# A change to a kernel

A Trainium2 kernel in raw Bass. Each change is traced through the code before it is run; then its result is given, and at the end why.

## The inputs

From the reference program:

~~~python
D_MODEL = 2048
BATCH = 1
SEQ = 256
DEPTH = 2
BRANCH_W = D_MODEL // 2
N_BRANCH = 4
CHUNK = 64
EPS = 1e-6
GDN_HEADS = 8
GDN_DK = BRANCH_W // GDN_HEADS
GDN_CONV = 4
GDN_QKV = 3 * BRANCH_W
HGRN_HEADS = 8
HGRN_DK = BRANCH_W // HGRN_HEADS
S5_GROUP = 16
S5_GROUPS = BRANCH_W // S5_GROUP
S5_STATE = 64
RET_HEADS = 8
RET_DK = BRANCH_W // RET_HEADS
ROPE_BASE = 10000.0
MAX_START = 4096
GATE_COLS = N_BRANCH * D_MODEL
SPLIT_SIZES = (GDN_QKV, GDN_HEADS, GDN_HEADS, BRANCH_W,
               BRANCH_W, BRANCH_W, BRANCH_W, BRANCH_W,
               BRANCH_W, BRANCH_W,
               BRANCH_W, BRANCH_W, BRANCH_W, BRANCH_W,
               GATE_COLS)
N_IN = sum(SPLIT_SIZES)
kernel_name = 'hybrid_gdn_hgrn2_s5_retention_gated_merge'
~~~

The reference program's inputs, by name, type and shape:

~~~text
x: float32 [1, 256, 2048]
positions: int32 [1, 256]
norm_w: float32 [2, 2048]
w_in: float32 [2, 2048, 22544]
gdn_conv_w: float32 [2, 3072, 4]
gdn_a_log: float32 [2, 8]
gdn_dt_bias: float32 [2, 8]
gdn_norm_w: float32 [2, 128]
hgrn_lb_logits: float32 [2, 1024]
hgrn_norm_w: float32 [2, 128]
s5_lambda_re: float32 [2, 64, 64]
s5_lambda_im: float32 [2, 64, 64]
s5_log_dt: float32 [2, 64]
s5_b_re: float32 [2, 64, 64, 16]
s5_b_im: float32 [2, 64, 64, 16]
s5_c_re: float32 [2, 64, 16, 64]
s5_c_im: float32 [2, 64, 16, 64]
s5_d: float32 [2, 1024]
s5_glu_w: float32 [2, 1024, 1024]
s5_glu_b: float32 [2, 1024]
w_branch: float32 [2, 4, 1024, 2048]
w_out: float32 [2, 2048, 2048]
final_norm_w: float32 [2048]
~~~

## The kernel

This version passes the check below. Parts that the changes do not touch are left out, as marked.

~~~python
import math
from contextlib import ExitStack
import numpy as np
import concourse.bass as bass
from concourse import mybir
P = 128
D_MODEL, SEQ, DEPTH = 2048, 256, 2
BRANCH_W = D_MODEL // 2
UNITS = BRANCH_W // P
KT = D_MODEL // P
KB = BRANCH_W // P
EPS = 1e-6
# ... lines 13 to 16 left out
ST = 4
# ... lines 18 to 26 left out
(GAB, GZ, HQ, HF, HI, HG, SU, SZ, RQ, RK, RV, RG, GATES) = (
    OFF[1], OFF[3], OFF[4], OFF[5], OFF[6], OFF[7], OFF[8], OFF[9], OFF[10], OFF[11], OFF[12], OFF[13], OFF[14])
BLOCKS = (SU, GK, GQ, HF, HQ, GV, RQ, RK, RG, SZ)
(B_SU, B_GK, B_GQ, B_HF, B_HQ, B_GV, B_RQ, B_RK, B_RG, B_SZ) = range(10)
JOINT = (HI, RV, GZ, HG)
JOINT0, JOINTS = 12, KT // 2
NB = len(BLOCKS) + 2
HALF = 8
# ... lines 35 to 40 stand in the diff
STEPS = CHUNKS * N_BRANCH
GATE_SLOTS = KT // 2
BRANCH_SLOTS = KB // 2
GLU_SLOT0 = GATE_SLOTS
OUT_SLOT0 = KB + STEPS * (GATE_SLOTS + BRANCH_SLOTS)
POST_SLOTS = OUT_SLOT0 + CHUNKS * GATE_SLOTS
RAW_USES = UNITS * USES + POST_SLOTS // RING
SPLITS = RAW_USES * RING
# ... lines 49 to 51 left out
def gate_slot(q):
    return 0 if q == 0 else KB + q * (GATE_SLOTS + BRANCH_SLOTS)
def branch_slot(q):
    return gate_slot(q) + GATE_SLOTS + (KB if q == 0 else 0)
def block_slot(b):
    return 2 * b + (JOINTS if 2 * b >= JOINT0 else 0)
def block_read(b):
# ... lines 59 to 64 stand in the diff
SIN_TURN = 6.283185
MAGIC = 12582912.0
C1, C2 = 6.28125, 1.9352436065673828e-3
C3 = TWO_PI - C1 - C2
V_NORM, V_LB0, V_LB1, V_S5D, V_GLUB, V_GNW, V_HNW = 0, 16, 24, 32, 40, 48, 49
V_ROWS = 50
(C_NGC0, C_SUF0, C_NGC1, C_GC0, C_GC1, C_BETA0, C_BETA1) = range(7)
# ... lines 72 to 91 left out
    ahead = (np.arange(SEQ)[None, :] - i[:, None])[:, None, :]
# ... lines 93 to 111 left out
def trunk_kernel(nc, A, out):
# ... lines 113 to 116 left out
    with ctx:
# ... lines 118 to 121 left out
        def sem(name):
            return ctx.enter_context(nc.semaphore(name))
# ... lines 124 to 133 left out
        h_hi, h_lo = sb("h_hi", [P, KT, SEQ], f32r), sb("h_lo", [P, KT, SEQ], f32r)
        raw_w = [sb(f"raw_w{s}", [P, HALF, P]) for s in range(RING)]
        w_hi = [sb(f"w_hi{s}", [P, HALF, P], f32r) for s in range(RING)]
        w_lo = [sb(f"w_lo{s}", [P, HALF, P], f32r) for s in range(RING)]
# ... lines 138 to 145 left out
        ident, upto, neg_upto, after, mask_dt, mask_ds = (sq[:, a, :] for a in range(6))
# ... lines 147 to 166 left out
        w_ab = sb("w_ab", [P, KT * 2 * UNITS])
        w_abp = sb("w_abp", [P, 2 * KT * 2 * UNITS + P - 2 * UNITS], f32r)
# ... lines 169 to 250 left out
        PJ = [bank("PJ0"), bank("PJ1")]
# ... lines 252 to 254 left out
        x_banks = (GA, HA, SA, SB, RA, PJ[1])
        gate_banks = ((SB, HA), (PJ[0], PJ[1]))
        branch_banks = ((GA, GB), (SA, RA))
        turn_banks = (SB, HA, GA, GB)
        out_banks = ((PJ[0], PJ[1]), (SA, RA))
        squares_in, consts_in, x_in, pos_in, x_out = (
            sem("squares_in"), sem("consts_in"), sem("x_in"), sem("pos_in"), sem("x_out"))
        s5_in, s5_act, s5_dve = sem("s5_in"), sem("s5_act"), sem("s5_dve")
        vec_in, ab_in, params_in, params_used = sem("vec_in"), sem("ab_in"), sem("params_in"), sem("params_used")
# ... lines 264 to 269 stand in the diff
        bc_in, bc_used, bc_padded = sem("bc_in"), sem("bc_used"), sem("bc_padded")
        vec_rowsT, vec_ready = sem("vec_rowsT"), sem("vec_ready")
        s5_rows_ready, s5_rowsT, s5_par_ready = sem("s5_rows_ready"), sem("s5_rowsT"), sem("s5_par_ready")
        x_scaled, x_half, x_summed, x_weighed, final_ready, final_act, final_w_in = (
            sem("x_scaled"), sem("x_half"), sem("x_summed"), sem("x_weighed"), sem("final_ready"), sem("final_act"),
            sem("final_w_in"))
        diag_ready, sq_ready, ms_ready, rms_ready, h_ready = (
# ... lines 277 to 297 left out
        joint_half, joint_staged = sem("joint_half"), sem("joint_staged")
# ... lines 299 to 316 left out
        def _(sp):
            sp.dma_start(x_tok[:, 1, :], XV[:, 1, :]).then_inc(x_in, 16)
            sp.dma_start(sq[:, :, :], A["c_squares"]).then_inc(squares_in, 16)
            for l in range(DEPTH):
                r0 = l * RAW_USES
                def load(i, base, source):
                    sp.wait_ge(raw_used[i % RING], base + (i // RING + 1))
                    sp.dma_start(raw_w[i % RING][:, :, :], source.rearrange("l p k n -> (l p) k n")).then_inc(
                        raw_full[i % RING], 16)
                def load_joint(i, base, u):
                    sp.wait_ge(raw_used[i % RING], base + (i // RING + 1))
                    k0 = 2 * (i - JOINT0)
                    wide_w = raw_w[i % RING][:, :, :].rearrange("p (k t) n -> p k t n", t=len(JOINT))
                    for t, off in enumerate(JOINT):
                        sp.dma_start(wide_w[:, :, t, :], W[ds(l, 1), :, k0:k0 + 2, ds(u * P + off, P)].rearrange(
                            "l p k n -> (l p) k n")).then_inc(raw_full[i % RING], 16)
                for u in range(UNITS):
                    base = r0 + u * USES
                    for i in range(HALVES):
                        if l == 0 and u == 0 and i == RING - 1:
                            for name, dst in (("c_masks", masks), ("c_cmask", cmask)):
                                sp.dma_start(dst[:, :, :], A[name]).then_inc(consts_in, 16)
                            for name, dst in (("c_cols", ccols), ("c_steps", steps), ("c_lsel", lsel)):
# ... lines 340 to 345 stand in the diff
                        b = i // 2 if i < JOINT0 else (i - JOINTS) // 2
                        k0 = (i % 2) * HALF
                        load(i, base, W[ds(l, 1), :, k0:k0 + HALF, ds(u * P + BLOCKS[b], P)])
                post = r0 + UNITS * USES
                def load_wide(i, source):
                    sp.wait_ge(raw_used[i % RING], post + (i // RING + 1))
                    sp.dma_start(raw_w[i % RING][:, :, :].rearrange("p k n -> p (k n)").rearrange(
                        "p (k n) -> p k n", n=WIDE), source.rearrange("l p k n -> (l p) k n")).then_inc(
                        raw_full[i % RING], 16)
                for q in range(STEPS):
                    c, m = q // N_BRANCH, MERGE_ORDER[q % N_BRANCH]
                    n0 = GATES + m * D_MODEL + c * WIDE
                    for i in range(GATE_SLOTS):
                        load_wide(gate_slot(q) + i, W[ds(l, 1), :, 2 * i:2 * i + 2, n0:n0 + WIDE])
# ... lines 360 to 362 left out
                    for i in range(BRANCH_SLOTS):
                        load_wide(branch_slot(q) + i, WB[ds(l, 1), m, :, 2 * i:2 * i + 2, c * WIDE:(c + 1) * WIDE])
                for c in range(CHUNKS):
                    for i in range(GATE_SLOTS):
                        load_wide(OUT_SLOT0 + c * GATE_SLOTS + i,
                                  WO[ds(l, 1), :, 2 * i:2 * i + 2, c * WIDE:(c + 1) * WIDE])
            sp.wait_ge(mixed, DEPTH * STEPS)
            sp.dma_start(final_w, A["final_norm_w"].unsqueeze(0).to_broadcast([P, D_MODEL])).then_inc(final_w_in, 16)
            for c, ready in ((2, final_ready), (0, final_act), (3, final_ready), (1, final_act)):
                sp.wait_ge(ready, 1 if c in (2, 0) else 2)
                n = slice(c * WIDE, (c + 1) * WIDE)
                sp.dma_start(OV[:, :, n], x_tok[:, :, n]).then_inc(x_out, 16)
            sp.wait_ge(x_out, 16 * CHUNKS)
        @block.gpsimd
        def _(pool):
            pool.sem_inc(pj_read, 2)
            pool.sem_inc(split_used, RING)
# ... lines 380 to 385 stand in the diff
                pool.wait_ge(bc_used, n1)
                for a, name in enumerate(("s5_b_re", "s5_b_im")):
                    for j in range(ST):
                        pool.dma_start(b_raw[:, a, j, :], A[name][ds(l, 1), ds(u * (2 * ST) + 2 * j, 2), :, :]
                                       .rearrange("l g p c -> (l g p) c")).then_inc(bc_in, 16)
                for a, name in enumerate(("s5_c_re", "s5_c_im")):
                    pool.dma_start(c_raw[:, a, :], A[name][ds(l, 1), ds(u * (2 * ST), 2 * ST), :, :].rearrange(
# ... lines 393 to 395 left out
                scale = [s5_par[:, 2 + a, ds(n * ST, ST)].unsqueeze(2).to_broadcast([P, ST, S5_GROUP])
                         for a in range(2)]
                for a, (b, m) in enumerate(((0, 0), (1, 1), (0, 1), (1, 0))):
                    nc.gpsimd.tensor_tensor(b_t[:, a], b_raw[:, b], scale[m], ALU.mult)
# ... lines 400 to 406 left out
                for g in range(2):
# ... lines 408 to 410 left out
                    nc.gpsimd.tensor_tensor(bview[rows_g, 1, :, g, :], b_t[rows_g, 2], b_t[rows_g, 3],
                                            ALU.add)
                pool.drain().then_inc(bc_padded, 1)
            for l in range(DEPTH):
# ... lines 415 to 426 left out
                pool.dma_start(w_ab[:, :].rearrange("p (k n) -> p k n", k=KT),
# ... lines 428 to 439 left out
                    pool.wait_ge(consts_in, 16 * 5)
                    s5_matrices(0)
                for u in range(UNITS):
                    n1 = l * UNITS + u + 1
                    pool.wait_ge(dec_raised, n1)
                    nc.gpsimd.tensor_tensor(dec_t[:, 0:3:2, :], dec_t[:, 0:3:2, :],
                                            upto.unsqueeze(1).to_broadcast([P, 2, P]), ALU.mult).then_inc(dec_masked, 1)
# ... lines 447 to 459 stand in the diff
                        nc.gpsimd.tensor_tensor(ms[:, 2:4], ms[:, 2:4], mhalf[:, 0:2], ALU.pow)
                        pool.drain()
                        return nc.gpsimd.tensor_scalar(ms[:, 2:4], ms[:, 2:4], math.sqrt(P), 1.0, ALU.mult, ALU.mult)
                    pool.wait_ge(h_ms_ready, n1)
                    inverse_root(h_ms).then_inc(h_rs_ready, 1)
                    pool.wait_ge(g_ms_ready, n1)
                    inverse_root(g_ms)
# ... lines 467 to 475 left out
        def _(act):
# ... lines 477 to 481 left out
            def square_x(c, a):
                return A_(gate_s[:, a, :], x_tok[:, a, c * WIDE:(c + 1) * WIDE], ACT.Square,
                          accum_out=x_sq[:, c, a:a + 1])
            act.wait_ge(x_in, 16 * 2)
            for c in range(CHUNKS):
                square_x(c, 0)
                act.drain()
# ... lines 489 to 497 stand in the diff
                sl, rl = l * SPLITS, l * RAW_USES
                if l == 0:
                    split_hi(0, sl, rl, 0)
                    act.wait_ge(s5_dve, 1)
                    A_(s5_rows[:, 0, :], lam_t[:, 0, :], ACT.Exp)
                    A_(lam_t[:, 2, :], lam_t[:, 0, :], ACT.Tanh, scale=0.5)
                for i in range(KT // 2):
                    if l == 0 and i == 4:
                        split_hi(1, sl, rl, 0)
                    act.wait_ge(x_scaled, l * (KT // 2) + i + 1)
                    for j in range(2):
                        k = 2 * i + j
                        last = A_(h_hi[:, k, :], x_banks[i % XBANKS][:, j * SEQ:(j + 1) * SEQ], ACT.Copy,
                                  scale=vec[:, V_NORM + k:V_NORM + k + 1])
                    last.then_inc(h_hi_ready, 1)
                act.wait_ge(ab_in, 16 * l1)
                A_(w_abp[:, 0:KT * 2 * UNITS], w_ab[:, :], ACT.Copy).then_inc(ab_hi, 1)
                if l == 0:
                    act.wait_ge(s5_dve, 2)
                    A_(lam_t[:, 3, :], s5_rows[:, 1, :], ACT.Sin, scale=SIN_TURN)
                    A_(lam_t[:, 4, :], s5_rows[:, 1, :], ACT.Sin, scale=SIN_TURN / 2).then_inc(s5_act, 1)
                    split_hi(2, sl, rl, 0)
                    split_hi(3, sl, rl, 0)
                def phases(n):
                    for j in range(ST):
                        A_(s5_re[:, j, :], steps[:, :], ACT.Copy, scale=s5_par[:, 1, n * ST + j:n * ST + j + 1])
                    act.drain()
                    A_(s5_im, s5_re, ACT.Copy, bias=MAGIC).then_inc(phase_rounded, 1)
                def sines(n):
                    act.wait_ge(phase_ready, n + 1)
                    A_(s5_sin, s5_re, ACT.Sin, scale=-SIN_TURN)
                    A_(s5_cos, s5_re, ACT.Sin, scale=SIN_TURN / 2)
                    act.drain()
                def cosines():
                    A_(s5_cos, s5_cos, ACT.Square, scale=math.sqrt(2.0))
                    act.drain()
                    A_(s5_cos, s5_cos, ACT.Copy, scale=-1.0, bias=1.0).then_inc(sincos_ready, 1)
                def gate_logits():
                    act.wait_ge(ab_projected, l1)
                    A_(abT, RA[0:2 * UNITS, 0:SEQ], ACT.Copy).then_inc(ab_staged, 1)
                def gate_exps():
                    act.wait_ge(dve_p, l1)
                    A_(lb_t[:, 0:2, :], lb_t[:, 0:2, :], ACT.Exp)
                    A_(gate_t[:, 0], ab[:, :, 0:UNITS], ACT.Exp, scale=-1.0)
                    A_(gate_t[:, 2], gate_t[:, 2], ACT.Exp, scale=-1.0)
# ... lines 543 to 546 left out
                def rope_sines():
                    act.wait_ge(rope_ready, 1)
                    A_(rope_sin[:, :], rms, ACT.Sin, scale=SIN_TURN)
                    A_(rope_cos[:, :], rms, ACT.Sin, scale=SIN_TURN / 2)
                    act.drain()
                    A_(rope_cos[:, :], rope_cos[:, :], ACT.Square, scale=math.sqrt(2.0))
                    act.drain().then_inc(rope_done, 1)
                def delta_finish(v):
                    act.wait_ge(ga_w, (l * UNITS + v + 1) * GA_N)
                    A_(yT[:, 0, v, :], GA[:, 0:SEQ], ACT.Copy, scale=vec[:, V_GNW:V_GNW + 1]).then_inc(ga_r, 1)
                def spread_gates(v):
                    for a in range(2):
                        A_(g_later[:, a, :], after, ACT.Copy, scale=gate_g[:, a, ds(v, 1)])
                    A_(g_bc, ones[:, :], ACT.Copy, scale=gate_g[:, 1, ds(v, 1)])
                    act.drain().then_inc(spread_ready, 1)
                for u in range(UNITS):
                    n = l * UNITS + u
                    n1 = n + 1
                    s0, r0 = sl + u * HALVES, rl + u * USES
                    ga0, gb0 = n * GA_N, n * GB_N
                    ha0, sa0, cv0 = n * HA_N, n * SA_N, n * 3
                    def projected(b):
# ... lines 569 to 575 stand in the diff
                        A_(dec_t[:, 1, :], GB[:, 2 * P:3 * P], ACT.Exp, bias=unit_cols[:, u, C_SUF0:C_SUF0 + 1]).then_inc(gb_r, 1)
                    def decays_s():
                        act.wait_ge(gb_w, gb0 + 2)
                        A_(dec_s[:, :, :], GB[:, 0:2 * P].rearrange("p (a n) -> p a n", a=2), ACT.Exp).then_inc(gb_r, 1)
                    def stage_conv(b, m):
                        src = projected(b)
                        A_(conv_in[m][:, CONV - 1:], src, ACT.Copy)
                        A_((gk, gq, gv)[m], src, ACT.Copy, scale=tap(m, CONV - 1)).then_inc(pj_read, 1)
# ... lines 584 to 594 left out
                    def square_sums(src, ms, scale):
                        for a in range(2):
                            last = A_(junk[:, a, :], src[:, a * P:(a + 1) * P], ACT.Square,
                                      scale=scale[a], accum_out=ms[:, a:a + 1])
# ... lines 599 to 601 left out
                    def copy_r(s):
                        act.wait_ge(ga_w, ga0 + (4 + 2 * (s - 1)))
                        A_(blocks_of(rr[:, 1, :], 1 << s), in_turn(tt[:, 0, :], tt[:, 1, :], 1 << s), ACT.Copy)
                        A_(rr[:, 0, :], GA[:, 0:P], ACT.Copy).then_inc(ga_r, 1)
                    def stage_joint(a):
                        if a == 0:
                            act.wait_ge(ret_used, n1)
                            act.wait_ge(joint_half, n1)
                        else:
                            act.wait_ge(split_used, s0 + (JOINT0 + JOINTS + RING))
                        A_(hrv[:, a, :, :], PJ[a][:, 0:2 * P].rearrange("p (t n) -> p t n", t=2), ACT.Copy)
                        A_(yT[:, 0:2, u, a * P:(a + 1) * P], PJ[a][:, 2 * P:4 * P].rearrange("p (t n) -> p t n", t=2),
                           ACT.Silu).then_inc(pj_read, 1)
                    def finish(branch, bank_, weight):
                        return A_(gate_of(branch), bank_[:, 0:SEQ], ACT.Copy, scale=vec[:, weight:weight + 1])
                    def stage_rope(m, b):
                        src = projected(b)
                        A_(rx[m][:, :], src, ACT.Copy)
                        A_(rsw[m][0:64, :], src[64:128, :], ACT.Copy)
                        A_(rsw[m][64:128, :], src[0:64, :], ACT.Copy).then_inc(pj_read, 1)
                        act.drain().then_inc(rope_staged, 1)
                    def stage_bc():
                        act.wait_ge(sa_w, sa0 + 1)
                        A_(bc_T[:, :, :], SA, ACT.Copy).then_inc(sa_r, 1)
                    def stage_u():
                        act.wait_ge(s5_used, n1)
                        A_(s_u[:, :], projected(B_SU), ACT.Copy).then_inc(pj_read, 1)
# ... lines 629 to 677 left out
                    A_(hsig[:, 0, :], projected(B_HF), ACT.Tanh, scale=0.5).then_inc(pj_read, 1)
# ... lines 679 to 682 left out
                    A_(hf[:, :], hsig[:, 0, :], ACT.Identity, scale=lb[:, u, 0:1], bias=lb[:, u, 1:2])
                    A_(hk[:, :], hsig[:, 0, :], ACT.Identity, scale=lb[:, u, 2:3], bias=lb[:, u, 0:1])
# ... lines 685 to 716 left out
                    A_(h_att[:, 2, :], HA[:, 0:P], ACT.Copy)
                    A_(h_att1, HA[:, P:2 * P], ACT.Copy)
                    act.drain().then_inc(ha_r, 1)
                    act.wait_ge(gb_w, gb0 + 4)
                    for a in range(2):
                        A_(vb[:, a, :], GB[:, a * P:(a + 1) * P], ACT.Copy, scale=gfac[:, a:a + 1])
# ... lines 723 to 758 left out
                def ahead(j):
                    split_hi(j + RING, p0, pr, l1 * UNITS * (JOINTS // RING))
                def y_high(m):
                    hi = y_parts(MERGE_ORDER[m])[0]
                    src = y_whole(MERGE_ORDER[m])
                    for k in range(0, UNITS, 4):
                        last = A_(hi[:, k:k + 4, :], src[:, k:k + 4, :], ACT.Copy)
                    last.then_inc(y_hi_ready, 1)
                def open_gate(q):
                    if q:
                        act.wait_ge(mixed, q0 + q)
                    act.wait_ge(split_used, p0 + (gate_slot(q) + GATE_SLOTS + RING))
# ... lines 771 to 773 left out
                def turn_high(i):
                    act.wait_ge(turned, l * (KT // 2) + i + 1)
                    A_(h_hi[:, 2 * i:2 * i + 2, :], turn_banks[i % 4].rearrange("p (k n) -> p k n", k=2),
                       ACT.Copy).then_inc(turn_hi, 1)
                act.wait_ge(s5_used, l1 * UNITS + 1)
                for k in range(0, UNITS, 4):
                    A_(yT[:, 2, k:k + 4, :], yT[:, 2, k:k + 4, :], ACT.Gelu_apprx_tanh)
                act.drain()
# ... lines 782 to 794 stand in the diff
                    ahead(GLU_SLOT0 + v)
                    act.wait_ge(split_used, p0 + (GLU_SLOT0 + v + 1 + RING))
                    if v > 1:
                        act.wait_ge(glu_done, l * KB + v - 1)
                    A_(glu_s[v % 2], PJ[v % 2][:, 0:SEQ], ACT.Sigmoid,
                       bias=vec[:, V_GLUB + v:V_GLUB + v + 1]).then_inc(glu_sig, 1)
                    if v == 4:
# ... lines 802 to 821 left out
                for c in range(CHUNKS):
                    for j in range(OUT_SLOT0 + c * GATE_SLOTS, OUT_SLOT0 + (c + 1) * GATE_SLOTS):
# ... lines 824 to 828 left out
                        if c and j == OUT_SLOT0 + c * GATE_SLOTS + 1:
# ... lines 830 to 835 left out
                        if l1 < DEPTH and c == 1 and j == OUT_SLOT0 + GATE_SLOTS + 3:
                            phases(l1 * UNITS)
                        if l1 < DEPTH and c == 2 and j == OUT_SLOT0 + 2 * GATE_SLOTS + 3:
# ... lines 839 to 848 left out
            for c in range(2):
                for a in range(2):
                    xv = x_tok[:, a, c * WIDE:(c + 1) * WIDE]
                    last = A_(xv, xv, ACT.Copy, scale=x_rs[:, a:a + 1])
                last.then_inc(final_act, 1)
        @block.vector
        def _(dve):
# ... lines 856 to 865 left out
            nc.vector.memset(w_abp[:, 2 * KT * 2 * UNITS:].bitcast(f32), 0.0)
            def reduce_turns(dst, angle, n_buf):
                TS(n_buf, angle, 1.0 / TWO_PI, MAGIC, ALU.mult, ALU.add)
# ... lines 869 to 871 left out
                for c in (C1, C2, C3):
                    STT(angle, n_buf, -c, angle, ALU.mult, ALU.add)
# ... lines 874 to 887 left out
            def square_x(c, a, squares):
                xv = x_tok[:, a, c * WIDE:(c + 1) * WIDE]
                return STT(squares, xv, 1.0, xv, ALU.mult, ALU.mult, accum_out=x_sq[:, c, a:a + 1])
            def mean_part(n):
                dve.wait_ge(sq_ready, 2 * n - 1)
                TT(x_part[:, :], x_sq[:, 0, :], x_sq[:, 1, :], ALU.add)
                dve.drain()
                TT(x_part[:, :], x_part[:, :], x_sq[:, 2, :], ALU.add)
                dve.drain()
                TS(x_part[:, :], x_part[:, :], 1.0 / D_MODEL, EPS, ALU.mult, ALU.add)
                dve.drain()
            def mean_square(n):
                dve.wait_ge(sq_ready, 2 * n)
                STT(x_rs[:, :], x_sq[:, CHUNKS - 1, :], 1.0 / D_MODEL, x_part[:, :], ALU.mult, ALU.add).then_inc(
# ... lines 902 to 910 left out
            def rope_factors():
                dve.wait_ge(rope_done, 1)
                TS(rope_cos[:, :], rope_cos[:, :], -1.0, 1.0, ALU.mult, ALU.add)
                TS(rope_sin[:, :], rope_sin[:, :], ccols[:, 1:2], None, ALU.mult)
                dve.drain()
            def s5_growth():
# ... lines 917 to 920 left out
                TS(L(7), s5_rows[:, 0, :], -1.0, None, ALU.add)
# ... lines 922 to 924 left out
                TS(L(8), L(2), -1.0, 1.0, ALU.mult, ALU.add)
                TS(L(5), L(5), -2.0, None, ALU.mult)
                TT(L(10), L(10), L(11), ALU.add)
# ... lines 928 to 937 left out
                TT(L(8), L(8), L(7), ALU.add)
                TS(L(9), L(5), 1.0, None, ALU.add)
# ... lines 940 to 942 left out
            for c in range(CHUNKS):
                square_x(c, 1, region[:, 0:WIDE])
                dve.drain()
            mean_part(1)
            def s5_ratio():
                TT(L(8), L(8), L(9), ALU.mult)
                dve.drain()
                TT(L(8), L(8), L(5), ALU.add)
# ... lines 951 to 956 left out
                TT(L(5), L(5), L(6), ALU.add)
# ... lines 958 to 961 left out
                dve.drain().then_inc(s5_rows_ready, 1)
            def s5_params():
                dve.wait_ge(s5_rowsT, 1)
                CP(s5_par[:, :, 0:STATE_ROWS], GB[:, P:P + 4 * STATE_ROWS].rearrange("p (a n) -> p a n", a=4))
                dve.drain().then_inc(s5_par_ready, 1)
            def diagonal(n):
                dve.wait_ge(rms_ready, n)
# ... lines 969 to 977 stand in the diff
                a0 = l * 2
                sl = l * SPLITS
                mean_square(l1)
                dve.wait_ge(vec_rowsT, l1)
                CP(vec[:, :], GB[:, 0:V_ROWS]).then_inc(vec_ready, 1)
                dve.wait_ge(squares_in, 16)
                diagonal(l1)
                if l == 0:
                    s5_angles()
                else:
                    split_lo(RING - 1, sl)
# ... lines 989 to 991 left out
                for i in range(KT // 2):
                    dve.wait_ge(h_hi_ready, l * (KT // 2) + i + 1)
                    for j in range(2):
                        k = 2 * i + j
                        last = STT(h_lo[:, k, :], x_banks[i % XBANKS][:, j * SEQ:(j + 1) * SEQ],
                                   vec[:, V_NORM + k:V_NORM + k + 1], h_hi[:, k, :].bitcast(f32), ALU.mult, ALU.subtract)
                    last.then_inc(h_ready, 1)
                    if l == 0 and i in (3, 6):
                        split_lo(i // 6, sl)
                dve.wait_ge(ab_hi, l1)
                TT(w_abp[:, KT * 2 * UNITS:2 * KT * 2 * UNITS], w_ab[:, :], w_abp[:, 0:KT * 2 * UNITS].bitcast(f32),
                   ALU.subtract).then_inc(ab_split, 1)
                if l == 0:
                    split_lo(2, sl)
                    split_lo(3, sl)
                    s5_growth()
                def gate_sums():
# ... lines 1009 to 1016 left out
                    TT(gate_t[:, 1], ab[:, :, UNITS:2 * UNITS],
                       dt_bias[:, :].unsqueeze(1).to_broadcast([P, 2, UNITS]), ALU.add)
# ... lines 1019 to 1022 left out
                def gate_steps():
                    dve.wait_ge(act_p, l1)
                    TS(gate_t[:, 0], gate_t[:, 0], 1.0, None, ALU.add)
                    TT(gate_t[:, 3], gate_t[:, 3], gate_t[:, 2], ALU.add)
# ... lines 1027 to 1031 left out
                def bounds():
                    if l == 0:
                        dve.wait_ge(consts_in, 16 * 5)
                    TT(lb_t[:, 2, :], lb_t[:, 0, :], lb_t[:, 1, :], ALU.add)
# ... lines 1036 to 1041 left out
                    STT(lb_t[:, 1, :], lb_t[:, 1, :], lsel[:, ds(l, 1)], lb_t[:, 0, :], ALU.mult, ALU.add)
# ... lines 1043 to 1045 left out
                    TS(lb[:, :, 0], lb_t[:, 2, :], -0.5, 0.5, ALU.mult, ALU.add)
                    TS(lb[:, :, 1], lb_t[:, 2, :], 0.5, 0.5, ALU.mult, ALU.add)
                    TS(lb[:, :, 2], lb_t[:, 2, :], 0.5, -0.5, ALU.mult, ALU.add)
# ... lines 1049 to 1056 left out
                def ret_variance(v):
                    dve.wait_ge(ra_w, (l * UNITS + v) * RA_N + 2)
                    for a in range(2):
                        nc.vector.bn_stats(r_st[:, a, :], RA[:, a * P:(a + 1) * P])
                    dve.drain()
                    for a in range(2):
                        nc.vector.bn_aggr(r_mv[:, a, :], r_st[:, a, :])
                    dve.drain()
                    TS(r_rs[:, :], r_mv[:, :, 1], EPS, None, ALU.add)
                    dve.drain().then_inc(r_var_ready, 1)
# ... lines 1067 to 1077 left out
                for u in range(UNITS):
# ... lines 1079 to 1089 left out
                    def conv_taps(m):
                        dve.wait_ge(conv_staged, cv0 + (m + 1))
                        t = (gk, gq, gv)[m]
                        for k in range(CONV - 2, -1, -1):
                            last = STT(t, conv_in[m][:, k:k + SEQ], tap(m, k), t, ALU.mult, ALU.add)
                            if k:
                                dve.drain()
# ... lines 1097 to 1103 stand in the diff
                    def invert(s):
                        if s + 1 < LEVELS:
                            level_mask(s + 1)
                        dve.wait_ge(ga_w, ga0 + (5 + 2 * (s - 1)))
                        if s + 1 < LEVELS:
                            for m in range(2):
                                t = in_turn(tt[:, 2 * m, :], tt[:, 2 * m + 1, :], 1 << s)
# ... lines 1111 to 1124 left out
                    def s5_add(half):
                        j = slice(2 * half, 2 * half + 2)
                        TT(s5_re[:, j], s5_p[:, 0:2], s5_q[:, 0:2], ALU.add)
                        TT(s5_im[:, j], s5_p[:, 2:4], s5_q[:, 2:4], ALU.subtract)
                        dve.drain()
                    def s5_scan(half):
                        for j in range(2 * half, 2 * half + 2):
                            mag = s5_par[:, 0, ds(l * STATE_TILES + u * ST + j, 1)].to_broadcast([P, SEQ])
                            for v in (s5_re, s5_im):
                                nc.vector.tensor_tensor_scan(v[:, j, :], mag, v[:, j, :], 0.0, ALU.mult, ALU.add)
                    def s5_back(step):
                        dve.drain()
                        a, b, c, op = ((s5_p, s5_re, s5_cos, ALU.mult), (s5_q, s5_im, s5_sin, ALU.mult),
                                       (s5_p, s5_p, s5_q, ALU.subtract), (s5_re, s5_re, s5_sin, ALU.mult),
                                       (s5_im, s5_im, s5_cos, ALU.mult), (s5_q, s5_im, s5_re, ALU.add))[step]
# ... lines 1140 to 1168 left out
                    def rope(m):
# ... lines 1170 to 1173 left out
                        last = TT(rx[m][:, :], rx[m][:, :], rsw[m], ALU.add)
# ... lines 1175 to 1201 left out
                    else:
                        ahead(0)
                        ahead(1)
                        ret_variance(u - 1)
# ... lines 1206 to 1208 left out
                        ahead(2)
                        s5_add(0)
                        conv_taps(0)
                        ahead(3)
                        ahead(4)
                        s5_turn(1)
                        conv_taps(1)
# ... lines 1216 to 1225 stand in the diff
                    dve.drain()
                    TT(gfac[:, 2:4], gfac[:, 0:2], gnorm[:, 0:2], ALU.mult)
                    dve.drain()
                    TS(gfac[:, 4:6], gfac[:, 2:4], -1.0, None, ALU.mult)
                    dve.wait_ge(ga_w, ga0 + 1)
                    dve.wait_ge(gb_r, gb0 + 3)
                    for a in range(2):
# ... lines 1233 to 1247 left out
                    STT(tt[:, 1:4:2, :], GA[:, 0:2 * P].rearrange("p (a n) -> p a n", a=2), -1.0,
                        ident.unsqueeze(1).to_broadcast([P, 2, P]), ALU.mult, ALU.add)
# ... lines 1250 to 1326 left out
                    STT(vt[:, :], GA[:, 0:P], gfac[:, 5:6], vb[:, 1, :], ALU.mult, ALU.add)
# ... lines 1328 to 1343 left out
                    STT(yT[:, 2, ds(u, 1), :].rearrange("p a n -> p (a n)"), s_u[:, :],
                        vec[:, ds(u + V_S5D, 1)], SA[:, 0:SEQ], ALU.mult, ALU.add).then_inc(sa_r, 1)
# ... lines 1346 to 1365 left out
                def ahead(j):
                    split_lo(j + RING, p0)
                def mix_branch(q):
                    c, m = q // N_BRANCH, q % N_BRANCH
                    mv = merged[:, :, c * WIDE:(c + 1) * WIDE]
# ... lines 1371 to 1374 left out
                    if m:
                        dve.drain()
                        TT(mv, mv, gate_s, ALU.add)
                    dve.drain().then_inc(mixed, 1)
                def turn_low(i):
                    dve.wait_ge(turn_hi, l * (KT // 2) + i + 1)
                    TT(h_lo[:, 2 * i:2 * i + 2, :], turn_banks[i % 4].rearrange("p (k n) -> p k n", k=2),
                       h_hi[:, 2 * i:2 * i + 2, :].bitcast(f32), ALU.subtract).then_inc(turn_lo, 1)
                def residual(c):
                    if c == CHUNKS - 1:
                        dve.wait_ge(x_half, l1)
                        xv = x_tok[:, 0, c * WIDE:(c + 1) * WIDE]
                        TT(xv, xv, out_banks[c % 2][0][:, :], ALU.add).then_inc(x_summed, 1)
                        dve.wait_ge(split_used, p0 + (OUT_SLOT0 + (c + 1) * GATE_SLOTS + RING))
                        xv = x_tok[:, 1, c * WIDE:(c + 1) * WIDE]
                        TT(xv, xv, out_banks[c % 2][1][:, :], ALU.add).then_inc(x_summed, 1)
                        dve.drain()
                        square_x(c, 1, region[:, 4096:4096 + WIDE])
                        dve.drain()
                        return
                    dve.wait_ge(split_used, p0 + (OUT_SLOT0 + (c + 1) * GATE_SLOTS + RING))
# ... lines 1396 to 1412 stand in the diff
                    dve.wait_ge(glu_sig, l * KB + (v + 1))
                    TT(zs[:, v], zs[:, v], glu_s[v % 2], ALU.mult)
                    dve.drain()
                    TT(zs[:, v], zs[:, v], yT[:, 2, v], ALU.mult).then_inc(glu_done, 1)
                    if v in (1, 4):
                        y_low(1 if v == 1 else 2)
                for j in range(branch_slot(0), branch_slot(0) + BRANCH_SLOTS):
# ... lines 1420 to 1436 left out
                for c in range(CHUNKS):
                    for j in range(OUT_SLOT0 + c * GATE_SLOTS, OUT_SLOT0 + (c + 1) * GATE_SLOTS):
# ... lines 1439 to 1443 left out
                        if l1 < DEPTH and c == 1 and j == OUT_SLOT0 + GATE_SLOTS + 5:
                            s5_phases(l1 * UNITS)
                        if c == CHUNKS - 1 and j == OUT_SLOT0 + c * GATE_SLOTS + 3:
                            mean_part(l1 + 1)
                            if l1 == DEPTH:
                                dve.wait_ge(final_w_in, 16)
                                for b in range(CHUNKS - 1):
                                    n = slice(b * WIDE, (b + 1) * WIDE)
                                    TT(x_tok[:, :, n], x_tok[:, :, n],
                                       final_w[:, n].unsqueeze(1).to_broadcast([P, 2, WIDE]), ALU.mult).then_inc(
# ... lines 1454 to 1457 left out
            n = slice((CHUNKS - 2) * WIDE, (CHUNKS - 1) * WIDE)
# ... lines 1459 to 1461 left out
            n = slice((CHUNKS - 1) * WIDE, CHUNKS * WIDE)
# ... lines 1463 to 1466 left out
        def _(pe):
            def MM(o, w, m, start=True, stop=True):
                return nc.tensor.matmul(o, w, m, start=start, stop=stop)
            TR = nc.tensor.transpose
            pe.wait_ge(squares_in, 16)
            def three_pass(o, w, k, h, first, last):
                (wh, wl), (mh, ml) = w(k), h(k)
                MM(o, wh, mh, first, False)
                MM(o, wh, ml, False, False)
                return MM(o, wl, mh, False, last)
            for l in range(DEPTH):
# ... lines 1478 to 1482 left out
                x0 = l * (KT // 2)
# ... lines 1484 to 1491 left out
                for i in range(KT // 2):
# ... lines 1493 to 1500 left out
                def ab_project():
                    pe.wait_ge(ab_split, l1)
                    for k in range(KT):
                        last = three_pass(
                            RA[:, 0:SEQ],
                            lambda k: (w_abp[:, k * AB:k * AB + P], w_abp[:, (KT + k) * AB:(KT + k) * AB + P]), k,
                            lambda k: (h_hi[:, k, :], h_lo[:, k, :]), k == 0, k == KT - 1)
# ... lines 1508 to 1517 left out
                for u in range(UNITS):
# ... lines 1519 to 1522 left out
                    r0 = rl + u * USES
                    def project(i):
                        b, h = i // 2 if i < JOINT0 else (i - JOINTS) // 2, i % 2
                        o = PJ[b % 2]
                        if h == 0:
                            pe.wait_ge(pj_read, pj0 + (block_read(b) + 1))
                        def is_split(j):
# ... lines 1530 to 1535 stand in the diff
                                              k, lambda k: (h_hi[:, h * HALF + k, :], h_lo[:, h * HALF + k, :]),
                                              h == 0 and k == 0, h == 1 and k == HALF - 1)
                        last.then_inc(split_used, 1)
# ... lines 1539 to 1556 stand in the diff
                    def g_decay_t():
                        pe.wait_ge(cols_ready, l1)
                        pe.wait_ge(spread_ready, n1)
                        pe.wait_ge(gb_r, gb0 + 1)
                        for a in range(2):
                            MM(GB[:, a * P:(a + 1) * P], g_later[:, a, :], upto)
                        MM(GB[:, 2 * P:3 * P], g_bc, upto).then_inc(gb_w, 1)
                    def g_decay_s():
# ... lines 1565 to 1791 left out
                def wide(i, banks, k0, hi, lo, first, last_k, half=False):
                    slot_ready(i)
                    w = [t[i % RING][:, :, :].rearrange("p k n -> p (k n)") for t in (w_hi, w_lo)]
                    order = [(j, a) for j in range(2) for a in range(2)]
                    if half:
                        order = [(j, a) for a in range(2) for j in range(2)]
                    for j, a in order:
                        k = k0 + j
                        wh, wl = (t[:, j * WIDE:(j + 1) * WIDE] for t in w)
                        mh, ml = (t[:, k, a * P:(a + 1) * P] for t in (hi, lo))
                        MM(banks[a][:, :], mh, wh, first and j == 0, False)
                        MM(banks[a][:, :], mh, wl, False, False)
                        last = MM(banks[a][:, :], ml, wh, False, last_k and j == 1)
                        if half and (j, a) == (1, 0):
                            last.then_inc(x_half, 1)
                    last.then_inc(split_used, 1)
                def gate(q):
                    if q > 1:
                        pe.wait_ge(gated, q0 + (q - 1))
                    for i in range(GATE_SLOTS):
                        wide(gate_slot(q) + i, gate_banks[q % 2], 2 * i, h_hi, h_lo, i == 0, i == GATE_SLOTS - 1)
# ... lines 1813 to 1819 stand in the diff
                    if i == 0:
                        pe.wait_ge(y_lo_ready, l * N_BRANCH + min(q + 1, N_BRANCH))
                        if q > 1:
                            pe.wait_ge(mixed, q0 + (q - 1))
                        if q == 1:
                            pe.wait_ge(sa_r, l1 * UNITS * SA_N + 1)
                            pe.wait_ge(ra_r, l1 * UNITS * RA_N + 1)
# ... lines 1827 to 1840 left out
                for v in range(KB):
# ... lines 1842 to 1845 left out
                    for k in range(KB):
                        last = three_pass(PJ[v % 2][:, 0:SEQ], lambda k: (w_hi[i % RING][:, k, :], w_lo[i % RING][:, k, :]),
# ... lines 1848 to 1870 left out
                for c in range(CHUNKS):
# ... lines 1872 to 1877 left out
                    for i in range(GATE_SLOTS):
# ... lines 1879 to 1883 left out
                        wide(OUT_SLOT0 + c * GATE_SLOTS + i, out_banks[c % 2], 2 * i, h_hi, h_lo,
                             i == 0, i == GATE_SLOTS - 1, i == GATE_SLOTS - 1 and c == CHUNKS - 1)
# ... lines 1886 to 1898 left out
~~~

## The check

Each version is built for the chip and then run in the instruction-level simulator with its race detector on. The run must end, and the outputs must be finite and agree with the reference within bounds. A version can fail by a data race, a semaphore race, a deadlock, NaN or inf, wrong values, a read of memory that it has not written, or a refusal by the build. The simulator fills memory that was never written with NaN and refuses most reads of bytes that still belong to an earlier tile.

## Change 1, to the kernel above

~~~diff
--- before.py
+++ after.py
@@ -35,6 +35,8 @@
 RING = 4
 HALVES = 2 * len(BLOCKS) + JOINTS
 USES = HALVES // RING
+DMA_LOW = (6, 8, 10, 16, 18, 20, 22, 24)
+OWN = HALF // 2
 MERGE_ORDER = (0, 1, 3, 2)
 WIDE = 512
 CHUNKS = D_MODEL // WIDE
@@ -59,6 +61,8 @@
     return b + (2 if 2 * b >= JOINT0 else 0)
 def joints_landed(i):
     return min(max((i - JOINT0) // RING + 1, 0), JOINTS // RING)
+def lows_made(n, i):
+    return n * len(DMA_LOW) + DMA_LOW.index(i) + 1
 LEVELS = 7
 NEG = -1.0e30
 TWO_PI = 2.0 * math.pi
@@ -264,6 +268,7 @@
         raw_full = [sem(f"raw_full{s}") for s in range(RING)]
         raw_used = [sem(f"raw_used{s}") for s in range(RING)]
         hi_ready, split_used = sem("hi_ready"), sem("split_used")
+        high_negated, low_landed = sem("high_negated"), sem("low_landed")
         h_hi_ready = sem("h_hi_ready")
         y_hi_ready, y_lo_ready = sem("y_hi_ready"), sem("y_lo_ready")
         ret_in = sem("ret_in")
@@ -340,6 +345,8 @@
                                 sp.dma_start(dst[:, :], A[name]).then_inc(consts_in, 16)
                             sp.dma_start(vn[:, :, :].rearrange("p a n -> p (a n)").bitcast(i32),
                                          A["positions"].to_broadcast([P, SEQ])).then_inc(pos_in, 16)
+                        if i - RING in DMA_LOW:
+                            sp.wait_ge(low_landed, 16 * lows_made(l * UNITS + u, i - RING))
                         if JOINT0 <= i < JOINT0 + JOINTS:
                             load_joint(i, base, u)
                             continue
@@ -380,6 +387,12 @@
             for s in raw_used + [ga_r, gb_r, ha_r, ra_r, sa_r, gdn_qkv_used, hgrn_used, ret_used, s5_used,
                                  bc_used, params_used]:
                 pool.sem_inc(s, 1)
+            def add_raw(i, n):
+                if lows_made(n, i) > 1:
+                    pool.wait_ge(low_landed, 16 * (lows_made(n, i) - 1))
+                pool.wait_ge(high_negated, lows_made(n, i))
+                pool.dma_start(w_lo[i % RING][:, OWN:, :], raw_w[i % RING][:, OWN:, :], accum_op=ALU.add).then_inc(
+                    low_landed, 16)
             def s5_matrices(n):
                 l, u = n // UNITS, n % UNITS
                 n1 = n + 1
@@ -447,13 +460,21 @@
                     if u:
                         pool.wait_ge(r_var_ready, n1 - 1)
                         nc.gpsimd.tensor_tensor(r_rs[:, :], r_rs[:, :], mhalf[:, 0:2], ALU.pow).then_inc(r_rs_ready, 1)
+                    for i in DMA_LOW:
+                        if i < 10:
+                            add_raw(i, n1 - 1)
                     pool.wait_ge(gsum_ready, n1)
                     nc.gpsimd.tensor_tensor(gnorm[:, :], gnorm[:, :], mhalf[:, 0:4], ALU.pow).then_inc(
                         gnorm_ready, 1)
+                    if 10 in DMA_LOW:
+                        add_raw(10, n1 - 1)
                     pool.dma_start(ret_decay[:, :], A["c_ret"][:, ds(u, 1), :].rearrange(
                         "p a n -> p (a n)")).then_inc(ret_in, 16)
                     if n1 < DEPTH * UNITS:
                         s5_matrices(n1)
+                    for i in DMA_LOW:
+                        if i > 10:
+                            add_raw(i, n1 - 1)
                     def inverse_root(ms):
                         nc.gpsimd.tensor_tensor(ms[:, 2:4], ms[:, 0:2], eps_p[:, :], ALU.add)
                         pool.drain()
@@ -489,9 +510,12 @@
             act.drain().then_inc(sq_ready, 2)
             act.wait_ge(s5_in, 16 * 3)
             A_(log_dt[:, :], log_dt[:, :], ACT.Exp).then_inc(s5_act, 1)
-            def split_hi(i, s0, r0, joints):
+            def split_hi(i, s0, r0, joints, negate=False):
                 act.wait_ge(split_used, s0 + (i + 1))
                 act.wait_ge(raw_full[i % RING], 16 * (r0 + i // RING + 1) + 16 * (len(JOINT) - 1) * joints)
+                if negate:
+                    A_(w_lo[i % RING][:, OWN:, :], raw_w[i % RING][:, OWN:, :], ACT.Copy, scale=-1.0).then_inc(
+                        high_negated, 1)
                 A_(w_hi[i % RING][:, :, :], raw_w[i % RING][:, :, :], ACT.Copy).then_inc(hi_ready, 1)
             for l in range(DEPTH):
                 l1 = l + 1
@@ -569,7 +593,7 @@
                         act.wait_ge(split_used, s0 + (block_slot(b) + 2 + RING))
                         return PJ[b % 2][:, 0:SEQ]
                     def ahead(i):
-                        split_hi(i + RING, s0, r0, n * (JOINTS // RING) + joints_landed(i + RING))
+                        split_hi(i + RING, s0, r0, n * (JOINTS // RING) + joints_landed(i + RING), i + RING in DMA_LOW)
                     def decays_t():
                         act.wait_ge(gb_w, gb0 + 1)
                         A_(dec_t[:, 0:3:2, :], GB[:, 0:2 * P].rearrange("p (a n) -> p a n", a=2), ACT.Exp).then_inc(dec_raised, 1)
@@ -782,13 +806,12 @@
                 A_(gelu_hi, yT[:, 2], ACT.Copy).then_inc(gelu_hi_done, 1)
                 ahead(0)
                 delta_finish(UNITS - 1)
-                ahead(1)
-                ahead(2)
-                ahead(3)
+                for j in range(1, 6):
+                    ahead(j)
                 act.wait_ge(ra_w, l1 * UNITS * RA_N)
                 act.drain()
                 y_high(0)
-                for j in range(4, GATE_SLOTS):
+                for j in range(6, GATE_SLOTS):
                     ahead(j)
                 open_gate(0)
                 for v in range(KB):
@@ -969,9 +992,9 @@
                 for a in range(2):
                     TS(am[:, a, :], ident, x_rs[:, a:a + 1], None, ALU.mult)
                 dve.drain().then_inc(diag_ready, 1)
-            def split_lo(i, s0):
+            def split_lo(i, s0, ks=HALF):
                 dve.wait_ge(hi_ready, s0 + (i + 1))
-                TT(w_lo[i % RING][:, :, :], raw_w[i % RING][:, :, :], w_hi[i % RING][:, :, :].bitcast(f32),
+                TT(w_lo[i % RING][:, 0:ks, :], raw_w[i % RING][:, 0:ks, :], w_hi[i % RING][:, 0:ks, :].bitcast(f32),
                    ALU.subtract).then_inc(raw_used[i % RING], 1)
             for l in range(DEPTH):
                 l1 = l + 1
@@ -1097,7 +1120,7 @@
                         last.then_inc(conv_summed, 1)
                     s0 = sl + u * HALVES
                     def ahead(i):
-                        split_lo(i + RING, s0)
+                        split_lo(i + RING, s0, OWN if i + RING in DMA_LOW else HALF)
                     def level_mask(s):
                         TT(blocks_of(xm[s % 2][:, 0, :], 1 << s), in_turn(am[:, 0, :], am[:, 1, :], 1 << s),
                            in_turn(lower[:, s, :], upper[:, s + 1, :], 1 << s), ALU.mult)
@@ -1216,10 +1239,11 @@
                         ret_finish(u - 1)
                         ahead(5)
                         s5_add(1)
-                        ahead(6)
                     dve.wait_ge(gb_w, gb0 + 3)
                     TS(gnorm[:, :], GB[:, 0:4], EPS, None, ALU.add).then_inc(gb_r, 1)
                     dve.drain().then_inc(gsum_ready, 1)
+                    if u:
+                        ahead(6)
                     dve.wait_ge(gnorm_ready, n1)
                     TT(gfac[:, 0:2], gnorm[:, 0:2], unit_cols[:, u, C_BETA0:C_BETA1 + 1], ALU.mult)
                     TS(gfac[:, 6:8], gnorm[:, 2:4], DK_SCALE, None, ALU.mult)
@@ -1396,17 +1420,17 @@
                     for a in range(2):
                         xv = x_tok[:, a, c * WIDE:(c + 1) * WIDE]
                         TT(xv, xv, out_banks[c % 2][a][:, :], ALU.add).then_inc(x_summed, 1)
+                ret_variance(UNITS - 1)
                 dve.wait_ge(gelu_hi_done, l1)
                 TT(gelu_lo, yT[:, 2], gelu_hi.bitcast(f32), ALU.subtract).then_inc(gelu_split, 1)
-                ret_variance(UNITS - 1)
                 ahead(0)
                 ret_normalize(UNITS - 1)
-                ahead(1)
-                ahead(2)
+                for j in range(1, 5):
+                    ahead(j)
                 ret_finish(UNITS - 1)
-                ahead(3)
+                ahead(5)
                 y_low(0)
-                for j in range(4, GATE_SLOTS):
+                for j in range(6, GATE_SLOTS):
                     ahead(j)
                 for v in range(KB):
                     ahead(GLU_SLOT0 + v)
@@ -1530,6 +1554,8 @@
                             pe.wait_ge(raw_used[j % RING], r0 + (j // RING + 2))
                         is_split(i)
                         for k in range(HALF):
+                            if i in DMA_LOW and k == OWN:
+                                pe.wait_ge(low_landed, 16 * lows_made(n, i))
                             if u == 0 and b == 0 and k % 2 == 0:
                                 pe.wait_ge(h_ready, x0 + (h * HALF + k) // 2 + 1)
                             last = three_pass(o[:, 0:SEQ], lambda k: (w_hi[i % RING][:, k, :], w_lo[i % RING][:, k, :]),
@@ -1539,18 +1565,22 @@
                     def project_joint(i):
                         pe.wait_ge(raw_used[i % RING], r0 + (i // RING + 2))
                         w = [t[i % RING][:, :, :].rearrange("p k n -> p (k n)") for t in (w_hi, w_lo)]
-                        for a in range(2):
-                            if i == JOINT0:
+                        order = [(a, j) for a in range(2) for j in range(2)]
+                        if i in DMA_LOW:
+                            order = [(a, j) for j in range(2) for a in range(2)]
+                        for a, j in order:
+                            if i == JOINT0 and j == 0:
                                 pe.wait_ge(pj_read, pj0 + (JOINT0 // 2 + a + 1))
-                            for j in range(2):
-                                k = 2 * (i - JOINT0) + j
-                                wh, wl = (t[:, j * WIDE:(j + 1) * WIDE] for t in w)
-                                mh, ml = (t[:, k, a * P:(a + 1) * P] for t in (h_hi, h_lo))
-                                MM(PJ[a][:, :], mh, wh, k == 0, False)
-                                MM(PJ[a][:, :], mh, wl, False, False)
-                                last = MM(PJ[a][:, :], ml, wh, False, k == KT - 1)
-                                if a == 0 and k == KT - 1:
-                                    last.then_inc(joint_half, 1)
+                            if i in DMA_LOW and (a, j) == (0, 1):
+                                pe.wait_ge(low_landed, 16 * lows_made(n, i))
+                            k = 2 * (i - JOINT0) + j
+                            wh, wl = (t[:, j * WIDE:(j + 1) * WIDE] for t in w)
+                            mh, ml = (t[:, k, a * P:(a + 1) * P] for t in (h_hi, h_lo))
+                            MM(PJ[a][:, :], mh, wh, k == 0, False)
+                            MM(PJ[a][:, :], mh, wl, False, False)
+                            last = MM(PJ[a][:, :], ml, wh, False, k == KT - 1)
+                            if a == 0 and k == KT - 1:
+                                last.then_inc(joint_half, 1)
                         last.then_inc(split_used, 1)
                     def gdn_bank(stage):
                         pe.wait_ge(ga_r, ga0 + (stage + 1))
@@ -1813,7 +1843,7 @@
                         if q == 0 and i == 0:
                             g_turn(UNITS - 1)
                             r_out(UNITS - 1)
-                        if q == 0 and i == 2:
+                        if q == 0 and i == 4:
                             r_turn(UNITS - 1)
                 def branch(q, i):
                     hi, lo = y_parts(MERGE_ORDER[q % N_BRANCH])
~~~

### Trace

1. The hunks in order.
   - Constants: `DMA_LOW`, `OWN = 4`.
   - `lows_made(n, i)`, a count of adds.
   - Semaphores `high_negated`, `low_landed`.
   - SP: a `low_landed` wait before a load when `i - RING in DMA_LOW`.
   - Pool: `add_raw`, an accumulating DMA from `raw_w` into `w_lo[:, 4:, :]`, with three call places per unit.
   - Activation: `split_hi` gains a negated copy into `w_lo[:, 4:, :]`; `ahead` passes the flag; the post-stage order changes.
   - Vector: `split_lo` takes `ks`; `ahead` passes 4 or 8; `ahead(6)` moves; the post-stage order changes.
   - PE: `low_landed` waits in `project` and `project_joint`, with a reordered joint loop; `r_turn` moves from i == 2 to i == 4.

2. Arithmetic of the new path. Activation writes -round(raw) into the f32r upper half, then the DMA adds raw, leaving raw - hi. `w_hi` is the same rounding of the same bytes, so the result is the old low part. The Trainium skill's DMA page allows accumulate and cast only from GpSimd, and `pool.dma_start` is that queue. Both operands are [128, 4, 128] in SBUF, so the shapes match.

3. Is the accumulate ordered after its seed? `pool.wait_ge(high_negated, lows_made(n, i))`: unit 0, i=6 waits 1; i=24 waits 8; unit 1, i=6 waits 9. Activation increments once per listed slot, in slot order if its `ahead` calls ascend. The increment is attached to the copy itself. The seed is ordered.

4. Can Activation seed `w_lo` while PE still reads it? `act.wait_ge(split_used, s0 + (i + 1))` with the initial 4: for i=8 this needs s0+9, so slots through 4 are finished. Slot 4 is the previous user of ring slot 0, so the overwrite is safe. Vector writes `0:4` and Activation writes `4:8`, which are disjoint.

5. Can increments of `low_landed` mix? The DMA page warns that two DMAs in flight on one semaphore make an intermediate count ambiguous. `if lows_made(n, i) > 1: pool.wait_ge(low_landed, 16 * (lows_made(n, i) - 1))` allows only one add at a time: i=8 in unit 0 waits 16, i=24 waits 112, and i=6 of unit 1 waits 128. Each full multiple has one meaning. Closed.

6. Does PE read the upper low half only after the add? In `project`, the wait stands at k == 4 and takes 16*lows_made. For i=24 in unit 0 that is 128. In `project_joint`, slots 16 and 18 use order (0,0),(1,0),(0,1),(1,1). j=0 reads flattened columns 0:512, exactly k 0..3, and j=1 reads k 4..7. The wait sits before (0,1), and (1,1) follows it in PE order. At i=12, `pj_read` is waited at j == 0 for each a, before each bank's first write. `joint_half` fires only at i=19, a=0, j=1, where the old order is kept. Start and stop flags fall on the same k in both banks.

7. The accumulate also reads `raw_w[i % RING][:, OWN:, :]`. Which line keeps SP from refilling that buffer too early? `raw_used` is incremented by `split_lo`, which now covers only the lower half and waits only `hi_ready`. Hence the new line: `if i - RING in DMA_LOW: sp.wait_ge(low_landed, 16 * lows_made(l * UNITS + u, i - RING))`. HALVES = 20 + 8 = 28, USES = 7. First trip: load 10 goes into ring slot 2 and waits for the add of 6 (16). Middle: load 20 waits for the add of 16 (unit 0: 64). Load 22 waits for 18, 24 for 20, and 26 for 22 (7th, 112).

8. The last listed slot is 24, whose buffer is `raw_w[0]`. Its successor would be i = 28, which `for i in range(HALVES)` never reaches. The next load into `raw_w[0]` is i = 0 of the following unit, with i - RING = -4, not in `DMA_LOW`. Its only waits are in `load`: `sp.wait_ge(raw_used[0], base + 1)`. With l=0, u=1, base = 7, so the value is 8.

9. Does raw_used[0] >= 8 imply the add of 24 is over? The initial increment gives 1, and the splits of 0, 4, 8, 12, 16, 20, 24 give 8. The last comes from Vector's `split_lo(24, ..., OWN)`, which waits `hi_ready` of slot 24. Activation's seed precedes that `hi_ready`, but completion of the Pool DMA does not. The DMA may be unissued or still reading when SP writes `raw_w[0]`.

10. Could another path close it? Completion of the add of 24 shows through `low_landed` = 128. Its explicit waiters are PE at k == 4 of slot 24 and the next unit's `add_raw(6)` on Pool. SP's waits before the load at issue are raw_used for slots 21, 22, 23 and `low_landed` 112, none downstream of 128. SP's first wait at 144 is at load 10 of unit 1, after load 0. Vector's split of 24 itself precedes PE's use of slot 24, so that PE wait cannot reach `raw_used` count 8. Nor do queues help: the DMA page says that the ordering a kernel author has is the completion semaphore, and this pair comes from two issuing engines, on two queues. The read of `raw_w[0][:, 4:, :]` and the refill are unordered.

11. The end of a layer has the same gap. After unit 7, `load_wide(gate_slot(0) + 0)` writes `raw_w[0]` with only raw_used[0] >= post + 1 and no `low_landed` wait.

12. Could Pool block for ever? Adds 16 to 24 stand before `inverse_root(h_ms)`, and each waits for Activation to seed it. If Activation or PE needed `h_rs_ready` before slot 24 was seeded, a cycle would form. The order of the `ahead` calls and those waits is in omitted lines, so this stays open. For the early part, adds 6 and 8 precede `gnorm_ready`, and 10 follows it. For u > 0, Vector's `ahead(6)` now follows `gsum_ready`, which Pool needs; it waits slot 10's `hi_ready`, not the add.

13. The post-stage reorders keep slots ascending: Activation 0, 1..5, 6, 7; Vector 0, 1..4, 5, 6, 7. `ret_variance` moving ahead of the gelu low part adds no shared buffer in the printed lines. `r_turn` at i=4 delays a PE step; Activation's `ra_w` wait now follows the split of slot 9, which needs PE through gate slot 5. Seen exactly, `ahead(5)` is `split_hi(9)` with split_used >= p0+10, meaning slots 0..5.

14. That needs correcting: with the initial 4, p0+10 means six slots, 0..5, are done. PE reaches slot 5 only after `r_turn` at i=4. `r_turn` needs `ret_normalize` on Vector, placed after `ahead(0)` = split of slot 4, needing slot 0; `ret_finish`, placed after `ahead(4)` = split of slot 8, needing slots 0..4, in turn waits for `r_turn`. Whether slot 4 runs before `r_turn` depends on where the hook sits relative to `wide`; the printed lines place it after `wide(gate_slot(q) + i, ...)`, so slot 4 is finished. No cycle there.

15. Weighing: step 8 is a missing order present in every unit on printed lines, between a DMA read and a DMA write of the same SBUF bytes. The Pool ordering of step 12 is only possible. The forecast is a data race on `raw_w[0]`.

Verdict before the run: it fails with a data race (chance of passing: 20 in 100).

### Result

The version failed with a data race.

~~~text
RaceCondition: Single-core race (core 0)
WRITE(raw_w0) without proper synchronization with prior op READ(raw_w0) that updates low_landed to 128, but this WRITE only waited on low_landed >= 112. Both are SDMA packets (numbered per (queue, engine) ring, over the whole run, in the order their producers registered them): prior is packets on SWDGE queue 0 (qPoolDynamic) engines 0,1,2,3,4,5,6,7,8,9,10,11,12,13,14,15 (#39 on engine 0); current is packets on HWDGE queue of SP (qSPDynamicHW) engines 0,1,2,3,4,5,6,7,8,9,10,11,12,13,14,15 (#60 on engine 0): different DMA queues, and nothing but a waited semaphore orders packets across queues. R [cut]
Prior Instruction I-2502 :  PL DMACopy wait:S[high_negated]>=8 out=[dt.float32r@w_lo0_set+512:[[1024, 128], [1, 512]]] in=[dt.float32@raw_w0_set+512:[[1024, 128], [1, 512]]] queue=qPoolDynamic mode=Copy oob_is_err=True cce_op=AluOpType.add single_packet=False ant_dge_precooked=False  update:S[low_landed]+=16
Current Instruction I-148 :  SP DMACopy wait:S[raw_used0]>=8 out=[dt.float32@raw_w0_set:[[1024, 128], [128, 8], [1, 128]]] in=[dt.float32@w_in_set+8336:[[22544, 128], [2885632, 8], [1, 128]]] queue=qSPDynamicHW mode=Copy oob_is_err=True cce_op=AluOpType.bypass single_packet=False ant_dge_precooked=True  update:S[raw_full0]+=16
  Fi
~~~

## Trying a fix

Steps 8 to 11 found this. The prior read is the add of slot 24, bringing `low_landed` to 128; the current write is load 0 of unit 1, with `raw_used0` at 8 and SP at 112. Layer ends need the missing wait too.

~~~diff
--- before.py
+++ after.py
@@ -346,4 +346,6 @@
                             sp.dma_start(vn[:, :, :].rearrange("p a n -> p (a n)").bitcast(i32),
                                          A["positions"].to_broadcast([P, SEQ])).then_inc(pos_in, 16)
+                        if u and i == 0:
+                            sp.wait_ge(low_landed, 16 * lows_made(l * UNITS + u - 1, HALVES - RING))
                         if i - RING in DMA_LOW:
                             sp.wait_ge(low_landed, 16 * lows_made(l * UNITS + u, i - RING))
@@ -355,4 +357,5 @@
                         load(i, base, W[ds(l, 1), :, k0:k0 + HALF, ds(u * P + BLOCKS[b], P)])
                 post = r0 + UNITS * USES
+                sp.wait_ge(low_landed, 16 * lows_made(l * UNITS + UNITS - 1, HALVES - RING))
                 def load_wide(i, source):
                     sp.wait_ge(raw_used[i % RING], post + (i // RING + 1))
~~~

Before reusing `raw_w[0]`, SP now waits for 128 after unit 0 and 1024 after unit 7 of layer 0. The next add waits for the same count, so no increment mixes. The split of the newly loaded slot already needs slot 24 finished on PE, which needs that add, so these waits should close no cycle. Later faults in left-out lines, especially a Pool ordering or the post stage, remain the main risk. Chance of passing: 83 in 100.

The patched version passed the check.

The run confirms that the patch cures the fault: all eight adds per unit stay, and the refill of `raw_w[0]` waits for the last one. It gives up only the overlap of that add with load 0 of the next unit or post stage, and with the SP loads behind it. The two waits were tested together, so the post-stage one is not proven alone, and the patched version was not run on a chip.

## Why change 1 failed

The rule, as the message puts it, is that nothing but a waited semaphore orders packets across queues, and the Trainium skill's DMA page says to wait on the first DMA's completion semaphore before issuing the second. Before the change, Vector's full-width subtraction was the last reader of `raw_w`, so `raw_used` alone covered the refill. A chip is exposed too: new weights could be added to the old negated high part.

The trace in hindsight. Steps 8 to 11 decided it, and they hold. Step 7 lists the loads that the new wait guards, but omits load 12, which waits for the add of 8, and load 14, which waits for that of 10. The layer-end gap of step 11 never showed as a message of its own; the patched version has a wait there as well. Steps 12 to 14 leaned in part on left-out lines, though the place of the `r_turn` hook, after `wide`, is printed as step 14 says. Step 14 opens with "That needs correcting", but step 13 already gave slots 0..5, so there was nothing to correct. The patched version passed with all the listed slots, 24 included, so the cycle left open in step 12 did not appear.

To carry over. When a DMA becomes an extra reader of a ring buffer and its guard is keyed on `i - RING` inside a loop, check the last RING slots, whose buffers are refilled by the next unit or stage.
